# A change to a kernel

A Trainium2 kernel in Tile. Each change is traced through the code before it is run; then its result is given, and at the end why.

## The inputs

From the reference program:

~~~python
D_MODEL = 1024
BATCH = 1
SEQ = 1024
DEPTH = 1
GRID_W = 64
CTX_LEN = 256
N_BRANCH = 4
BRANCH_W = D_MODEL // 4
S5_GROUP = 16
S5_GROUPS = BRANCH_W // S5_GROUP
S5_STATE = 64
NA_HEAD_DIM = 64
NA_HEADS = BRANCH_W // NA_HEAD_DIM
NA_WIN_ROWS = 8
NA_WIN_COLS = 16
NA_SCALE = NA_HEAD_DIM ** -0.5
CONV_W = 3
CHUNK = 128
SGU_GROUPS = 4
SGU_GROUP_W = BRANCH_W // SGU_GROUPS
D_FF = 4 * D_MODEL
N_MOD = 6
EPS = 1e-6
NEG_INF = -1e30
N_SLOTS = 9
IN_W = N_SLOTS * BRANCH_W + N_BRANCH * D_MODEL
SPLIT_IDX = tuple(BRANCH_W * k for k in range(1, N_SLOTS + 1))
kernel_name = 'hybrid_diffusion_parallel_mixer'
_first_inputs = setup_inputs
_narrow_inputs = setup_inputs
~~~

The reference program's inputs, by name, type and shape:

~~~text
x: float32 [1, 1024, 1024]
c: float32 [1, 1024]
ctx: float32 [1, 256, 1024]
c_ctx: float32 [1024]
ada_w: float32 [1, 1024, 6144]
ada_b: float32 [1, 6144]
norm_g: float32 [1, 2, 1024]
final_g: float32 [1024]
w_in: float32 [1, 1024, 6400]
w_branch: float32 [1, 4, 256, 1024]
w_out: float32 [1, 1024, 1024]
s5_lam_re: float32 [1, 2, 16, 64]
s5_lam_im: float32 [1, 2, 16, 64]
s5_log_dt: float32 [1, 2, 16]
s5_b_re: float32 [1, 2, 16, 64, 16]
s5_b_im: float32 [1, 2, 16, 64, 16]
s5_c_re: float32 [1, 2, 16, 16, 64]
s5_c_im: float32 [1, 2, 16, 16, 64]
s5_d: float32 [1, 256]
s5_glu_w: float32 [1, 256, 256]
s5_glu_b: float32 [1, 256]
na_rpb: float32 [1, 4, 15, 31]
conv_w: float32 [1, 3, 256]
sgu_ln_g: float32 [1, 256]
sgu_ln_b: float32 [1, 256]
sgu_w: float32 [1, 4, 128, 128]
sgu_b: float32 [1, 4, 128]
w_ff1: float32 [1, 1024, 4096]
w_ff2: float32 [1, 4096, 1024]
~~~

## The kernel

This version passes the check below. Parts that the changes do not touch are left out, as marked.

~~~python
import math
from contextlib import ExitStack
import numpy as np
import concourse.bass as bass
import concourse.tile as tile
from concourse import mybir
from concourse.masks import make_identity
from concourse._compat import with_exitstack
F32 = mybir.dt.float32
F32R = mybir.dt.float32r
I32 = mybir.dt.int32
AF = mybir.ActivationFunctionType
# ... lines 13 to 17 left out
L = 1024
LC = 256
NK = 8
EPS = 1e-6
NEG = -1e30
MAGIC = 12582912.0
TWO_PI = 2.0 * math.pi
PI_LO = 3.1415925
def _parts(value, bits):
    out = []
    rest = value
    for b in bits:
        m, e = math.frexp(rest)
        p = math.ldexp(math.floor(m * (1 << b)), e - b)
        out.append(p)
        rest -= p
# ... lines 34 to 39 stand in the diff
LN2_PARTS = _parts(math.log(2.0), (11, 12))
@with_exitstack
def tile_backbone(ctx: ExitStack, tc: tile.TileContext, a: dict, out: bass.AP):
    nc = tc.nc
    V = nc.vector
    S = nc.scalar
    G = nc.gpsimd
    T = nc.tensor
    def pool(name, **kw):
        return tc.tile_pool(name=name, bufs=kw.pop("bufs", 1), **kw)
    def tt(o, x, y, op):
        V.tensor_tensor(out=o, in0=x, in1=y, op=op)
    def ts(o, x, s1, op0, s2=None, op1=None, eng=None):
        kw = {} if op1 is None else {"op1": op1}
        (eng or V).tensor_scalar(out=o, in0=x, scalar1=s1, scalar2=s2, op0=op0, **kw)
    def stt(o, x, s, y, op0, op1):
        V.scalar_tensor_tensor(out=o, in0=x, scalar=s, in1=y, op0=op0, op1=op1)
    def split(hi, lo, src):
        S.activation(hi, src, AF.Copy)
        tt(lo, src, hi.bitcast(F32), ALU.subtract)
    def mm3(acc, w, x, start, stop):
        T.matmul(acc, w[0], x[0], start=start, stop=False)
        T.matmul(acc, w[0], x[1], start=False, stop=False)
# ... lines 63 to 69 stand in the diff
    ones = const.tile([128, 128], F32, name="ones")
    V.memset(ones, 1.0)
    onec = ones[:, 0:1]
    sil = const.tile([128, NK, 2], F32, name="sil")
    ngt = const.tile([128, 2, NK], F32, name="ngt")
    fgt = const.tile([128, NK], F32, name="fgt")
    adab = const.tile([128, 6 * NK], F32, name="adab")
    mod0 = const.tile([128, 2, 2, NK], F32, name="mod0")
    modl = []
    for i in range(4):
        modl.append(const.tile([128, NK], F32, name=f"modl{i}"))
    ud = dram.tile([16, 16, 8, 160], F32, name="ud")
    yd = dram.tile([16, 16, 8, 128], F32, name="yd")
# ... lines 83 to 88 stand in the diff
        ts(y.bitcast(I32), y.bitcast(I32), -1, ALU.mult, 0x5F3759DF, ALU.add)
        yield
        for _ in range(3):
            tt(q, y, y, ALU.mult)
            yield
            stt(q, q, -0.5, v, ALU.mult, ALU.mult)
            yield
            stt(y, q, 1.5, y, ALU.add, ALU.mult)
            yield
    def rsqrt_table(y, v, q):
        V.reciprocal(y, v)
        S.activation(y, y, AF.Sqrt)
        tt(q, y, y, ALU.mult)
        stt(q, q, -0.5, v, ALU.mult, ALU.mult)
        stt(y, q, 1.5, y, ALU.add, ALU.mult)
    def rsqrt(y, v, q, beside=()):
        for _ in rsqrt_steps(y, v, q):
            next(beside, END) if beside else None
    def fexp(o, x, t1, t2, ti):
        ts(t1, x, 1.0 / math.log(2.0), ALU.mult, MAGIC, ALU.add)
        yield
        ts(t1, t1, -MAGIC, ALU.add)
        yield
        stt(t2, t1, -LN2_PARTS[0], x, ALU.mult, ALU.add)
        yield
        stt(t2, t1, -LN2_PARTS[1], t2, ALU.mult, ALU.add)
        yield
        stt(t2, t1, -LN2_PARTS[2], t2, ALU.mult, ALU.add)
        ts(t1, t1, -127.0, ALU.max, 127.0, ALU.min)
        yield
        ts(o, t2, 1.0 / 5040.0, ALU.mult, 1.0 / 720.0, ALU.add)
        ts(t1, t1, 127.0, ALU.add)
        yield
        V.tensor_copy(ti, t1)
        for n in (120.0, 24.0, 6.0, 2.0, 1.0, 1.0):
            tt(o, o, t2, ALU.mult)
            yield
            ts(o, o, 1.0 / n, ALU.add)
            if n == 120.0:
                ts(ti, ti, 23, ALU.logical_shift_left)
# ... lines 129 to 131 left out
    def together(*chains):
        chains = list(chains)
        while chains:
            chains = [c for c in chains if next(c, END) is not END]
    def load_chunk(src, dma=None):
        raw = wpool.tile([128, 1024], F32, tag="raw", name="raw")
        (dma or nc.sync).dma_start(raw, src)
        return raw
    def load_w(src, shape):
        raw = load_chunk(src)
        hi = wpool.tile([128, 1024], F32R, tag="whi", name="whi")
        lo = wpool.tile([128, 1024], F32R, tag="wlo", name="wlo")
        split(hi, lo, raw)
        pat = dict(k=shape)
        return (hi.rearrange("p (k c) -> p k c", **pat), lo.rearrange("p (k c) -> p k c", **pat))
    def w_in(chunk):
        return load_w(a["w_in"][chunk], 8)
    right = ExitStack()
    P_al = right.enter_context(pool("p_al", side="right"))
    P_y = right.enter_context(pool("p_y", bufs=2, side="right", reuse_waits="tile"))
    alh = P_al.tile([128, NK, L], F32R, name="alh")
    all_ = P_al.tile([128, NK, L], F32R, name="all")
    psS = ExitStack()
    pq = psS.enter_context(tc.tile_pool(name="psS", bufs=1, space=PSUM, reuse_waits="tile"))
# ... lines 156 to 159 left out
    def ps_mm():
        return pp.tile([128, 512], F32, tag="mm", name="mm")
    def ps_t():
        return pp.tile([128, 512], F32, tag="t", name="pt")
    def ps_s():
        return pp.tile([128, 1024], F32, tag="s", name="sc", bufs=1)
    P_r = ExitStack()
    acp = P_r.enter_context(pool("p_ac", side="right"))
    ach = acp.tile([128, NK, LC], F32R, name="ach")
    acl = acp.tile([128, NK, LC], F32R, name="acl")
    P_v = ExitStack()
    pv = P_v.enter_context(pool("p_v"))
    vtok = pv.tile([128, 10, 256], F32, name="vtok")
    kctx = [pv.tile([128, LC], F32R, name=f"kctx{h}") for h in range(4)]
# ... lines 174 to 194 stand in the diff
        q = st.tile([128, ntile], F32, name=f"{tagp}_q")
        ts(v, ss, 1.0 / D, ALU.mult, EPS, ALU.add)
        if table:
            rsqrt_table(y, v, q)
        else:
            rsqrt(y, v, q, beside)
        return y
    def diag(st, y, t, bufs=2):
        dg = st.tile([128, 128], F32, tag="dg", name="dg", bufs=bufs)
        ts(dg, ident, y[:, t : t + 1], ALU.mult)
        return dg
    def bcast_rows(st, y, n, ps):
        rb = ps()
        for t in range(n):
            T.matmul(rb[:, t * 128 : (t + 1) * 128], ones, diag(st, y, t), start=True, stop=True)
        return rb
    def s5_params(prm):
        names = "dt z0 z1 t1 t2 mg den cr ci a0 a1 b0 b1".split()
        q = {n: s5p.tile([128, 16], F32, name=f"s5_{n}") for n in names}
        ti = s5p.tile([128, 16], I32, name="s5_ti")
        yield from fexp(q["dt"], ld, q["t1"], q["t2"], ti)
# ... lines 216 to 219 left out
        def angle(i, t1, t2):
            ts(t1, q["z1"], 1.0 / TWO_PI, ALU.mult, 0.25 * i, ALU.add)
            yield
            ts(t1, t1, MAGIC, ALU.add)
            yield
            ts(t1, t1, -MAGIC, ALU.add)
            yield
            x = q["z1"]
            for p in PI_PARTS:
                stt(t2, t1, -p, x, ALU.mult, ALU.add)
                yield
                x = t2
            if i:
                ts(t2, t2, 0.5 * math.pi, ALU.add)
                yield
            ts(sc[:, i], t2, -PI_LO, ALU.max, PI_LO, ALU.min)
        def den():
# ... lines 237 to 241 left out
            V.reciprocal(q["den"], q["den"])
        r8 = s5p.tile([128, 16], F32, name="r8")
        def magnitude():
            yield from fexp(q["mg"], q["z0"], q["t1"], q["t2"], ti)
# ... lines 246 to 260 left out
        def powers():
# ... lines 262 to 266 left out
            for n in (1, 2, 4):
                br = pwr[:, n : n + 1].to_broadcast([128, n, 16]) if n > 1 else pwr[:, 1:2]
                bi = pwi[:, n : n + 1].to_broadcast([128, n, 16]) if n > 1 else pwi[:, 1:2]
                t0, t1 = ta[:, 0, :n], ta[:, 1, :n]
# ... lines 271 to 289 left out
        def phasors():
            steps = [(sc[:, 1], sc[:, 0])] + [(e1r[:, i], e1i[:, i]) for i in range(2)] + [(epr[:, i], epi[:, i]) for i in range(8)]
# ... lines 292 to 300 left out
        def scale():
            yield
            ts(q["dt"], pwr[:, 1], -1.0, ALU.add)
            tt(q["b0"], pwi[:, 1], li, ALU.mult)
            yield
            tt(q["cr"], q["dt"], lr, ALU.mult)
            tt(q["ci"], pwi[:, 1], lr, ALU.mult)
            yield
            tt(q["cr"], q["cr"], q["b0"], ALU.add)
            tt(q["dt"], q["dt"], li, ALU.mult)
            yield
            tt(q["cr"], q["cr"], q["den"], ALU.mult)
            tt(q["ci"], q["ci"], q["dt"], ALU.subtract)
            yield
            tt(q["ci"], q["ci"], q["den"], ALU.mult)
# ... lines 316 to 350 left out
    class Norm:
# ... lines 352 to 356 left out
        def square(self, k):
            sq = st.tile([128, 512], F32, tag="sqa" if k == 0 else "sq", name="sq", bufs=1 if k == 0 else 2)[:, : self.n]
            if self.eng is G:
                G.tensor_tensor(out=sq, in0=self.src(k), in1=self.src(k), op=ALU.mult)
            else:
                S.activation(sq, self.src(k), AF.Square)
            self.sqs.append(sq)
        def add(self, eng=None):
            (eng or self.eng).tensor_tensor(out=self.sqs[0], in0=self.sqs[0], in1=self.sqs.pop(1), op=ALU.add)
        def sums(self, ks=range(NK), eng=None):
# ... lines 367 to 370 left out
        def total(self):
            for i, v in enumerate(self.sqs):
                for t in range(self.ntile):
                    T.matmul(self.ss[:, t : t + 1], v[:, t * 128 : (t + 1) * 128], onec,
                             start=(i == 0 and t == 0), stop=(i == 1 and t == self.ntile - 1))
        def rstd(self, beside=()):
            self.y = finish_rstd(st, self.ss[:, : self.ntile], self.ntile, self.tagp, beside=beside)
        def diags(self):
            self.dgs = [diag(st, self.y, t, 4) for t in range(self.ntile)]
        def spread(self):
            self.rb = self.ps()[:, : self.n]
            for t, dg in enumerate(self.dgs):
                T.matmul(self.rb[:, t * 128 : (t + 1) * 128], ones, dg, start=True, stop=True)
# ... lines 384 to 386 left out
    def x_mod(nrm, c0, ks, between=None):
        def scale(k):
            stt(nrm.src(k), nrm.src(k), mod0[:, 0, 1, k : k + 1], nrm.rb, ALU.mult, ALU.mult)
        scale(ks[0])
        for i, k in enumerate(ks):
# ... lines 392 to 395 left out
            hi, lo = alh[:, k, c0 : c0 + 512], all_[:, k, c0 : c0 + 512]
# ... lines 397 to 399 left out
    def c_mod(ks):
        rb = n1.rb
        def scale(k):
            stt(xc(k), xc(k), mod0[:, 1, 1, k : k + 1], rb, ALU.mult, ALU.mult)
# ... lines 404 to 410 left out
    class ModGroup:
# ... lines 412 to 435 left out
        def flip(self):
# ... lines 437 to 439 left out
            ks = slice(2 * g, 2 * g + 2)
# ... lines 441 to 443 left out
    def proj(w, half, ps=ps_mm):
        acc = ps()
# ... lines 446 to 450 left out
        acc = ps_mm()
# ... lines 452 to 454 left out
    def k_stacks(acc, n, dst):
        for h in range(2):
            src = acc[64 * h : 64 * h + 64, :n]
            hi = dst(h)[64 * h : 64 * h + 64]
            lo = dst(h)[64 - 64 * h : 128 - 64 * h]
# ... lines 460 to 523 left out
        for nm, src in (("r", wr), ("i", wi)):
# ... lines 525 to 551 left out
        xs = []
# ... lines 553 to 579 left out
        V.tensor_tensor_scan(out=flat(xr), data0=flat(rt), data1=flat(pr_), initial=0.0, op0=ALU.mult, op1=ALU.add)
        V.tensor_tensor_scan(out=flat(xi), data0=flat(rt), data1=flat(pi_), initial=0.0, op0=ALU.mult, op1=ALU.add)
# ... lines 582 to 598 left out
        py = ps_t()
# ... lines 600 to 608 left out
    def token_major(slot, hi, lo):
        for b in range(2):
            raw = load_chunk(a["w_in"][2 * slot + b])
            cs = slice(b * 128, (b + 1) * 128)
            split(hi[:, :, cs], lo[:, :, cs], raw.rearrange("p (k c) -> p k c", k=8))
    def token_tiles(x, t0, n, hi, lo, emit, dst0):
        accs = [ps_mm() for _ in range(n // 2)]
        for k in range(NK):
            for t in range(n):
# ... lines 618 to 620 left out
                first, last = k == 0 and t % 2 == 0, k == NK - 1 and t % 2 == 1
# ... lines 622 to 624 left out
        for i, acc in enumerate(accs):
            emit(dst0 + 2 * i, acc)
    xl = (alh, all_)
# ... lines 628 to 636 left out
    def bank(tag):
# ... lines 638 to 643 left out
    def v_step(x, accs, t0, n, k):
        for t in range(n):
            o = accs[t // 2][:, (t % 2) * 256 : (t % 2) * 256 + 256]
            xs = slice((t0 + t) * 128, (t0 + t + 1) * 128)
            first, last = k == 0 and t % 2 == 0, k == NK - 1 and t % 2 == 1
# ... lines 649 to 653 left out
        xs = slice(512 * half, 512 * half + 512)
# ... lines 655 to 657 left out
    def split_w(raw, eng=G):
        hi = wpool.tile([128, 1024], F32R, tag="whi", name="whi")
        lo = wpool.tile([128, 1024], F32R, tag="wlo", name="wlo")
        S.activation(hi, raw, AF.Copy)
        eng.tensor_tensor(out=lo, in0=raw, in1=hi.bitcast(F32), op=ALU.subtract)
# ... lines 663 to 667 left out
        eng.tensor_tensor(out=vwl[:, :, cs], in0=raw.rearrange("p (k c) -> p k c", k=8), in1=vwh[:, :, cs].bitcast(F32), op=ALU.subtract)
    def warm(n):
        for _ in range(n):
            T.matmul(wb[:, :128], ones, ones, start=True, stop=True)
    def v(k):
        return lambda: v_step(xl, b_v, 4 * cur, 4, k)
# ... lines 674 to 695 left out
        for _ in range(7):
# ... lines 697 to 768 left out
        for _ in prm_steps:
# ... lines 770 to 783 left out
            kt = st.tile([128, LC], F32, tag="sq", name="kt", bufs=2)
# ... lines 785 to 789 left out
    pp = psA.enter_context(tc.tile_pool(name="psA", bufs=3, space=PSUM, reuse_waits="tile"))
    P_s5 = ExitStack()
    s5 = P_s5.enter_context(pool("p_s5", reuse_waits="tile"))
    P_r.close()
    P_cs = ExitStack()
    cs = P_cs.enter_context(pool("p_cs", side="right", reuse_waits="tile"))
    done = {}
    def sgu():
# ... lines 798 to 803 left out
        vs = cs.tile([128, 8, 256], F32, name="vs")
        st6 = cs.tile([128, 8, 6], F32, name="st6")
        mv = cs.tile([128, 8, 2], F32, name="mv")
        rs = cs.tile([128, 8], F32, name="sgrs")
# ... lines 808 to 817 left out
        for t0 in (0, 4):
# ... lines 819 to 880 left out
    def s5_tail(s5):
# ... lines 882 to 902 left out
        nxt = load_y(0, 0)
        yield
        yield
        for blk in range(2):
            for half in range(2):
                y, u = nxt
                if (blk, half) != (1, 1):
                    nxt = load_y(blk + half, 1 - half)
# ... lines 911 to 936 left out
    def attention(at):
# ... lines 938 to 942 left out
        for pair in range(2):
            ks = [at.tile([128, L], F32R, tag=f"ks{h}", name=f"ks{h}") for h in range(2)]
# ... lines 945 to 962 left out
            for half in range(2):
                acc = proj(w, half)
                xs = slice(half * 512, half * 512 + 512)
                for h in range(2):
                    src = acc[64 * h : 64 * h + 64, :]
                    for d in range(2):
                        ds = slice(64 * d, 64 * d + 64)
# ... lines 970 to 979 left out
            def scores(i):
# ... lines 981 to 985 left out
                for h in range(2):
# ... lines 987 to 1001 left out
                    V.tensor_tensor_reduce(
                        out=e[:, 256 : 256 + nb], in0=sc[:, 256 : 256 + nb],
                        in1=bt[h][:, bias0 : bias0 + nr].rearrange("p s c -> p (s c)"),
                        scale=1.0, scalar=m[:, 0:1], op0=ALU.add, op1=ALU.max, accum_out=m[:, 1:2])
# ... lines 1006 to 1048 left out
            for i in range(8):
                nxt = scores(i + 1) if i < 7 else None
# ... lines 1051 to 1056 left out
    def side():
# ... lines 1058 to 1061 left out
        with pool("p_st", reuse_waits="tile") as st5:
            yield from s5_tail(st5)
        with pool("p_att", reuse_waits="tile") as at:
            yield from attention(at)
        P_v.close()
    def wb_load(gp, br, dq):
        hi = gp.tile([128, 2, 256], F32R, tag=f"gwh{br % 2}", name=f"gwh{br}")
        lo = gp.tile([128, 2, 256], F32R, tag=f"gwl{br % 2}", name=f"gwl{br}")
        raw = wpool.tile([128, 1024], F32, tag="raw", name="raw")
# ... lines 1071 to 1074 left out
    def gates(gp, branches, first, last):
        wyc = {}
        late = None
        def merge(br, y, d, half, sg, pm, new, end):
            ds = slice(d % 2 * 128, d % 2 * 128 + 128)
# ... lines 1080 to 1093 left out
        for d in range(NK):
# ... lines 1095 to 1097 left out
            for bi, (br, y) in enumerate(branches):
                w = w_in(18 + 8 * br + d)
                for half in range(2):
# ... lines 1101 to 1107 left out
                    late = (br, y, d, half, sg, pm, first and bi == 0, bi == len(branches) - 1)
# ... lines 1109 to 1118 left out
    def mods(gp):
        def load(mi, qr, i):
            raw = gp.tile([128, 2, 256], F32, tag="mraw", name="mraw", bufs=2)
            G.dma_start(raw, a["ada2"][mi, i * 256 : (i + 1) * 256, qr * 256 : (qr + 1) * 256].rearrange("(k p) c -> p k c", p=128))
            return raw
        todo = [(mi, qr, i) for mi in range(4) for qr in range(4) for i in range(4)]
        nxt = load(*todo[0])
        for n, (mi, qr, i) in enumerate(todo):
            raw = nxt
            if n + 1 < len(todo):
                nxt = load(*todo[n + 1])
            if i == 0:
                macc = gp.tile([128, 256], F32, tag="macc", name="mlacc", bufs=1)
                ts(macc, raw[:, 0], sil[:, 0, 0:1], ALU.mult)
            else:
                stt(macc, raw[:, 0], sil[:, 2 * i, 0:1], macc, ALU.mult, ALU.add)
            stt(macc, raw[:, 1], sil[:, 2 * i + 1, 0:1], macc, ALU.mult, ALU.add)
            yield
            if i < 3:
                continue
            pc = ps_t()
            for q in range(2):
                T.matmul(pc[:, q : q + 1], macc[:, q * 128 : (q + 1) * 128], onec, start=True, stop=True)
            c0 = 2 * qr
            tt(modl[mi][:, c0 : c0 + 2], pc[:, :2], adab[:, 16 + 8 * mi + c0 : 18 + 8 * mi + c0], ALU.add)
            if mi == 2 and qr == 3:
                stt(modl[2], modl[2], 1.0, ngt[:, 1], ALU.add, ALU.mult)
    chain = side()
    def weave(main, *others):
        left = [0.0] * len(others)
        for _ in main:
            for i, (gen, rate) in enumerate(others):
                left[i] += rate
                while left[i] >= 1.0:
                    left[i] -= 1.0
                    next(gen, END)
    weave(conv(), (chain, R_CONV))
    weave(sgu(), (chain, R_CONV))
    P_cs.close()
    with pool("p_g1", side="right", reuse_waits="tile") as gp:
        mod_steps = mods(gp)
        weave(gates(gp, ((2, done["conv"]), (3, done["sgu"])), True, None), (chain, R_G1), (mod_steps, R_MODS))
        y0 = late_y(gp, 0)
        weave(gates(gp, ((0, y0),), False, None), (chain, R_G1), (mod_steps, R_MODS))
        for gen in (chain, mod_steps):
            for _ in gen:
                pass
    P_m = ExitStack()
    mp = P_m.enter_context(pool("p_m", reuse_waits="tile"))
    mh = mp.tile([128, NK, L], F32R, name="mh")
    ml = mp.tile([128, NK, L], F32R, name="ml")
    with pool("p_g2", side="right", reuse_waits="tile") as gp:
        y1 = late_y(gp, 1)
        for _ in gates(gp, ((1, y1),), False, (mh, ml)):
# ... lines 1173 to 1307 stand in the diff
    def cols(v, k):
        return c(f(v).reshape(k, 128).T)
    w_in = f(inp["w_in"])[0]
    rpb = f(inp["na_rpb"])[0]
    pad = np.zeros((4, 15, 127), np.float32)
    pad[:, :, 48:79] = rpb
    toep = np.stack([pad[:, :, 63 - q : 127 - q] for q in range(64)], axis=1)
    rpbt = np.concatenate([toep[:, :, 1:15], toep[:, :, 0:14]], axis=1).reshape(4, 128, 14, 64)
    amask = np.zeros((128, 64), np.float32)
    for q in range(64):
        s = min(max(q - 8, 0), 48)
        m = np.full(64, NEG, np.float32)
# ... lines 1320 to 1322 left out
    ada = f(inp["ada_w"])[0]
    def dp(v):
        return c(np.moveaxis(f(v)[0], 1, 2).reshape((128, 16) + f(v).shape[4:]))
    d = {
        "xT": c(f(inp["x"])[0].T),
        "ctxT": c(f(inp["ctx"])[0].T),
        "cc": c(np.stack([cols(f(inp["c"])[0], 8), cols(inp["c_ctx"], 8)], axis=-1)),
        "ada01": c(ada[:, :2048].reshape(8, 128, 2, 4, 2, 128).transpose(3, 1, 0, 2, 4, 5).reshape(4, 128, 8, 512)),
        "ada2": c(np.moveaxis(ada[:, 2048:].reshape(1024, 4, 1024), 1, 0)),
        "adab": cols(f(inp["ada_b"])[0], 48),
        "ng": c(np.stack([cols(f(inp["norm_g"])[0, i], 8) for i in range(2)], axis=1)),
        "fg": cols(inp["final_g"], 8),
        "w_in": c(w_in.reshape(8, 128, 50, 128).transpose(2, 1, 0, 3).reshape(50, 128, 1024)),
# ... lines 1336 to 1342 stand in the diff
        "s5br": c(f(inp["s5_b_re"])[0].transpose(0, 2, 1, 3).reshape(128, 16, 16)),
        "s5bi": c(f(inp["s5_b_im"])[0].transpose(0, 2, 1, 3).reshape(128, 16, 16)),
        "s5cr": c(f(inp["s5_c_re"])[0].transpose(0, 3, 1, 2).reshape(128, 16, 16)),
        "s5ci": c(f(inp["s5_c_im"])[0].transpose(0, 3, 1, 2).reshape(128, 16, 16)),
        "s5d": cols(f(inp["s5_d"])[0], 2),
        "gluw": c(f(inp["s5_glu_w"])[0].reshape(2, 128, 256).transpose(1, 0, 2)),
        "glub": cols(f(inp["s5_glu_b"])[0], 2),
        "rpbt": c(rpbt),
        "amask": amask,
        "cw": c(f(inp["conv_w"])[0].reshape(3, 2, 128).transpose(2, 1, 0)),
        "lng": c(np.broadcast_to(f(inp["sgu_ln_g"])[0], (128, 256))),
        "lnb": c(np.broadcast_to(f(inp["sgu_ln_b"])[0], (128, 256))),
        "sguw": c(f(inp["sgu_w"])[0].transpose(2, 0, 1)),
        "sgub": c(np.repeat(f(inp["sgu_b"])[0].reshape(2, 2, 128), 64, axis=1).transpose(1, 0, 2)),
    }
    return d
def kernel(**inputs):
# ... lines 1360 to 1366 left out
    out = nc.dram_tensor("out_0", (D, L), F32, kind="ExternalOutput").ap()
# ... lines 1368 to 1370 left out
    return np.ascontiguousarray(r.results[0]["out_0"].T)[None]
~~~

## The check

Each version is built for the chip and then run in the instruction-level simulator with its race detector on. The run must end, and the outputs must be finite and agree with the reference within bounds. A version can fail by a data race, a semaphore race, a deadlock, NaN or inf, wrong values, a read of memory that it has not written, or a refusal by the build. The simulator fills memory that was never written with NaN and refuses most reads of bytes that still belong to an earlier tile. Tile gives a tile its slot at its first write; tiles of one tag take their slots in the order in which the code first writes them, while other ready work may be reordered; a deadlock over slots is found when the kernel is built.

## Change 1, to the kernel above

~~~diff
--- before.py
+++ after.py
@@ -34,6 +34,7 @@
     out.append(float(np.float32(rest)))
     return out
 PI_PARTS = _parts(TWO_PI, (9, 11, 11))
+PRO = 10
 R_CONV = 2
 R_G1 = 2.1
 R_MODS = 1.35
@@ -63,7 +64,8 @@
         T.matmul(acc, w[1], x[0], start=False, stop=stop)
     END = object()
     const = ctx.enter_context(pool("const"))
-    wpool = ctx.enter_context(pool("wpool", bufs=2))
+    P_w = ExitStack()
+    wpool = P_w.enter_context(pool("wpool", bufs=2, reuse_waits="tile"))
     dram = ctx.enter_context(tc.tile_pool(name="dscr", bufs=1, space=DRAM))
     ident = const.tile([128, 128], F32, name="ident")
     make_identity(nc, ident)
@@ -83,6 +85,9 @@
     kd = dram.tile([4, 128, 240], F32, name="kd")
     pmd = dram.tile([8, 128, 1024], F32, name="pmd")
     ysd = dram.tile([2, 128, 2, 1024], F32, name="ysd")
+    hld = dram.tile([128, NK, L], F32, name="hld")
+    m1d = dram.tile([PRO, 128, 512], F32, name="m1d")
+    hopd = [dram.tile([16, 128, 512], F32, name=f"hop{j}") for j in range(7)]
     def rsqrt_steps(y, v, q):
         ts(y.bitcast(I32), v.bitcast(I32), 1, ALU.logical_shift_right)
         yield
@@ -174,21 +179,20 @@
     P_prm = ExitStack()
     s5p = P_prm.enter_context(pool("p_prm"))
     run = {}
-    def sum_sq(sp, ss, x, k, n, eng):
-        nt = n // 128
+    def sum_sq(sp, x, k, eng, tag="sq", bufs=3):
+        sq = sp.tile([128, 512], F32, tag=tag, name="sq", bufs=bufs)
+        S.activation(sq, x, AF.Square)
         if k == 0:
-            run["sq"] = sp.tile([128, 512], F32, tag="sqa", name="sqa", bufs=1)
-            S.activation(run["sq"][:, :n], x, AF.Square)
-            return
-        sq = sp.tile([128, 512], F32, tag="sq", name="sq", bufs=2)
-        S.activation(sq[:, :n], x, AF.Square)
-        if k < NK - 1:
-            eng.tensor_tensor(out=run["sq"][:, :n], in0=run["sq"][:, :n], in1=sq[:, :n], op=ALU.add)
-            return
-        for i, v in enumerate((run["sq"], sq)):
-            for t in range(nt):
+            run["sq"] = sq
+        elif k < NK - 1:
+            eng.tensor_tensor(out=run["sq"], in0=run["sq"], in1=sq, op=ALU.add)
+        else:
+            run["last"] = sq
+    def sq_total(ss):
+        for i, v in enumerate((run["sq"], run["last"])):
+            for t in range(4):
                 T.matmul(ss[:, t : t + 1], v[:, t * 128 : (t + 1) * 128], onec,
-                         start=(i == 0 and t == 0), stop=(i == 1 and t == nt - 1))
+                         start=(i == 0 and t == 0), stop=(i == 1 and t == 3))
     def finish_rstd(st, ss, ntile, tagp, table=False, beside=()):
         v = st.tile([128, ntile], F32, name=f"{tagp}_v")
         y = st.tile([128, ntile], F32, name=f"{tagp}_y")
@@ -1173,135 +1177,487 @@
             pass
     right.close()
     psA.close()
+    tc_order = ExitStack()
+    tc_order.enter_context(tc.manual_schedule())
     right = ExitStack()
     P_hl = right.enter_context(pool("p_hl", side="right", reuse_waits="tile"))
-    hl = P_hl.tile([128, NK, L], F32, name="hl")
-    blh = P_hl.tile([128, NK, L], F32R, name="blh")
-    bll = P_hl.tile([128, NK, L], F32R, name="bll")
+    box = {"hl": P_hl.tile([128, NK, L], F32, tag="hl", name="hl")}
+    P_xa = right.enter_context(pool("p_xa", side="right", reuse_waits="tile"))
+    def x_op(pool_, j):
+        return [pool_.tile([128, 4, 512], F32R, tag=f"x{p}{j}", name=f"x{p}{j}") for p in "hl"]
+    xo = [x_op(P_xa, 0), x_op(P_xa, 1)]
+    fp = right.enter_context(pool("p_f1", side="right", reuse_waits="tile"))
     psB = ExitStack()
     pp = psB.enter_context(tc.tile_pool(name="psB", bufs=6, space=PSUM, reuse_waits="tile"))
+    T1s, T2s = slice(0, 512), slice(512, 1024)
     def ps_n():
         return pp.tile([128, 512], F32, tag="n", name="pn", bufs=2)
-    def second_norm(dp, ss, half):
-        xs = slice(half * 512, half * 512 + 512)
-        y = finish_rstd(dp, ss[:, :4], 4, f"rd{half}")
+    steps = []
+    todo = {}
+    WHERE = {0: (0, 0), 1: (0, 1), 2: (0, 0), 3: (1, 0), 4: "s3", 5: (0, 1), 6: (1, 1)}
+    READS = {4: ((0, 0), (1, 0)), 3: ((1, 0), (1, 1)), 2: ((0, 0), (1, 0)), 5: ((0, 0), (0, 1))}
+    def defer(n, f):
+        todo.setdefault(n, []).append(f)
+    def visits(us, js, sums=()):
+        vs = [dict(u=u, js=tuple(js), first=len(steps), pro=u < PRO, q={}, last={}) for u in us]
+        for j in js:
+            for v in vs:
+                if j != 4:
+                    v["last"][WHERE[j]] = len(steps) - 2
+                steps.append((v, j))
+        for v, at in zip(vs, sums):
+            for what, n in zip((4, 3, 2, 5), at):
+                if what in js or what in (2, 3):
+                    defer(v["first"] + n, lambda v=v, what=what: weight_sum(v, what))
+                    for qr in READS[what]:
+                        v["last"][qr] = max(v["last"].get(qr, 0), v["first"] + n)
+        return vs
+    everyone = []
+    for u in range(0, PRO, 2):
+        everyone += visits((u, u + 1), (0, 1))
+    for u in range(PRO):
+        everyone += visits((u,), (2, 3, 4, 5, 6), ((-5, -4, -3, -2),))
+    for u in range(PRO, 16):
+        everyone += visits((u,), range(7), ((-3, -2, -1, 0),))
+    for u in range(16, 28, 2):
+        everyone += visits((u, u + 1), range(7), ((-3, -2, -1, 2), (-1, 0, 1, 3)))
+    for u in (28, 30):
+        everyone += visits((u, u + 1), (0, 1, 2, 4, 6), ((-3, -2, -1, 0), (-1, 0, 1, 0)))
+    for u in (28, 30):
+        everyone += visits((u, u + 1), (3, 5), ((0, -3, -2, -1), (0, -2, -1, 0)))
+    def t_(tag, bufs, name=None, where=None):
+        return (where or fp).tile([128, 512], F32, tag=tag, name=name or tag, bufs=bufs)
+    fetches = {}
+    for qr in ((0, 0), (0, 1), (1, 0), (1, 1)):
+        users = [v for v in everyone if qr in v["last"]]
+        for i, v in enumerate(users):
+            n = v["first"] - 9
+            if i >= 3:
+                n = max(n, users[i - 3]["last"][qr])
+            fetches.setdefault(n, []).append((v, qr))
+    def fetch(n):
+        for v, (c, k) in fetches.pop(n, ()):
+            u = v["u"]
+            src = a["w_ff1"][2 * u + c] if u < 16 else a["w_ff2"][u - 16, c]
+            q = v["q"][c, k] = t_(f"q{c}{k}", 3, where=hp if c else fp)
+            nc.sync.dma_start(q, src[:, 512 * k : 512 * k + 512])
+    def weight_sum(v, what):
+        q = v["q"]
+        def add(o, x, y, op=ALU.subtract):
+            G.tensor_tensor(out=o, in0=x, in1=y, op=op)
+        if what == 4:
+            q["s3"] = t_("s3", 2, where=hp)
+            add(q["s3"], q[0, 0], q[1, 0])
+        elif what == 3:
+            add(q[1, 0], q[1, 0], q[1, 1], ALU.add)
+        elif what == 2:
+            add(q[0, 0], q[1, 0], q[0, 0])
+        else:
+            add(q[0, 1], q[0, 1], q[0, 0])
+    aops = {}
+    def prep(n):
+        v, j = steps[n]
+        hi = fp.tile([128, 512], F32R, tag="ah", name="ah", bufs=3)
+        lo = fp.tile([128, 512], F32R, tag="al", name="al", bufs=3)
+        split(hi, lo, v["q"][WHERE[j]])
+        aops[n] = (hi, lo)
+    live = {}
+    def product(n):
+        v, j = steps[n]
+        c = live.setdefault(v["u"], {})
+        name = "Z" if j == 1 or (v["pro"] and j == 0) else "Y" if j in (3, 5) else "X"
+        first = j in (0, 3) or (j == 1 and not v["pro"]) or (j == 2 and v["pro"])
+        if first:
+            c[name] = ps_mm()
+        bank = c[name]
+        hi, lo = aops.pop(n)
+        xh, xl = xo[j]
+        for k in range(4):
+            ks = slice(k * 128, k * 128 + 128)
+            T.matmul(bank, hi[:, ks], xh[:, k], start=first and k == 0, stop=False, skip_group_check=True)
+            T.matmul(bank, hi[:, ks], xl[:, k], start=False, stop=False, skip_group_check=True)
+            T.matmul(bank, lo[:, ks], xh[:, k], start=False, stop=k == 3, skip_group_check=True)
+    P_d = ExitStack()
+    dp = P_d.enter_context(pool("p_d", reuse_waits="tile"))
+    def second_scale(v, k, rb):
+        stt(v, v, modl[2][:, k : k + 1], rb, ALU.mult, ALU.mult)
+    def second_hi(v, k, x):
+        S.activation(x[0][:, k % 4], v, AF.Identity, bias=modl[1][:, k : k + 1])
+    def second_lo(v, k, x):
+        stt(x[1][:, k % 4], v, modl[1][:, k : k + 1], x[0][:, k % 4].bitcast(F32), ALU.add, ALU.subtract)
+    def first_half():
+        hl = box["hl"]
+        sq_total(box["ss"])
+        yield
+        y = finish_rstd(dp, box["ss"][:, :4], 4, "rd0")
         yield
         rb = bcast_rows(dp, y, 4, ps_n)
         yield
         for k in range(NK):
-            t1 = dp.tile([128, 512], F32, tag="t1", name="t1", bufs=2)
-            b = modl[1][:, k : k + 1]
-            hi = blh[:, k, xs]
-            stt(t1, hl[:, k, xs], modl[2][:, k : k + 1], rb, ALU.mult, ALU.mult)
-            S.activation(hi, t1, AF.Identity, bias=b)
-            stt(bll[:, k, xs], t1, b, hi.bitcast(F32), ALU.add, ALU.subtract)
-            yield
-    P_d = ExitStack()
-    dp = P_d.enter_context(pool("p_d", side="right", reuse_waits="tile"))
-    norm2 = []
-    for half in range(2):
-        xs = slice(half * 512, half * 512 + 512)
-        ss = ps_n()
-        for d in range(NK):
-            w = load_w(a["w_out"][d], 8)
-            acc = ps_mm()
-            for k in range(NK):
-                mm3(acc, (w[0][:, k], w[1][:, k]), (mh[:, k, xs], ml[:, k, xs]), k == 0, k == NK - 1)
-            xin = dp.tile([128, 512], F32, tag="xin", name="xin", bufs=2)
-            G.dma_start(xin, a["xT"][d * 128 : (d + 1) * 128, xs])
-            stt(hl[:, d, xs], acc, modl[0][:, d : d + 1], xin, ALU.mult, ALU.add)
-            sum_sq(dp, ss, hl[:, d, xs], d, 512, G)
-            for g in norm2:
-                next(g, END)
-                next(g, END)
-        norm2 = [second_norm(dp, ss, half)]
+            v = hl[:, k, T1s]
+            second_scale(v, k, rb)
+            second_hi(v, k, xo[k // 4])
+            if k:
+                second_lo(hl[:, k - 1, T1s], k - 1, xo[(k - 1) // 4])
+            yield
+        second_lo(hl[:, 7, T1s], 7, xo[1])
+        yield
+    outs = [(half, d) for half in range(2) for d in range(NK)]
+    w_raw = {}
+    w_split = {}
+    accs = {}
+    def w_load(i):
+        w_raw[i] = load_chunk(a["w_out"][outs[i][1]])
+    def w_prep(i):
+        hi = wpool.tile([128, 1024], F32R, tag="whi", name="whi")
+        lo = wpool.tile([128, 1024], F32R, tag="wlo", name="wlo")
+        split(hi, lo, w_raw.pop(i))
+        w_split[i] = tuple(w.rearrange("p (k c) -> p k c", k=8) for w in (hi, lo))
+    def out_evac(i):
+        half, d = outs[i]
+        xs = T2s if half else T1s
+        h = box["hl"][:, d, xs]
+        stt(h, accs.pop(i), modl[0][:, d : d + 1], xins.pop(i), ALU.mult, ALU.add)
+        nc.sync.dma_start(hld[:, d, xs], h)
+        sum_sq(dp, h, d, G)
+    xins = {}
+    def x_load(i):
+        half, d = outs[i]
+        xins[i] = dp.tile([128, 512], F32, tag="xin", name="xin", bufs=3)
+        nc.sync.dma_start(xins[i], a["xT"][d * 128 : (d + 1) * 128, T2s if half else T1s])
+    norm = None
+    w_load(0)
+    w_load(1)
+    w_prep(0)
+    x_load(0)
+    for i, (half, d) in enumerate(outs):
+        xs = T2s if half else T1s
+        acc = accs[i] = ps_mm()
+        w = w_split.pop(i)
+        for k in range(NK):
+            mm3(acc, (w[0][:, k], w[1][:, k]), (mh[:, k, xs], ml[:, k, xs]), k == 0, k == NK - 1)
+        if i:
+            out_evac(i - 1)
+        if i + 1 < len(outs):
+            x_load(i + 1)
+            w_prep(i + 1)
+        if i + 2 < len(outs):
+            w_load(i + 2)
+        if i == NK:
+            box["ss"] = ps_n()
+            norm = first_half()
+        if norm:
+            next(norm, END)
+            next(norm, END)
+        if i == len(outs) - 4:
+            for n in sorted(n for n in fetches if n < 0):
+                fetch(n)
+        if i == len(outs) - 1:
+            for _ in norm:
+                pass
+            for n in range(2):
+                prep(n)
+    out_evac(len(outs) - 1)
+    product(0)
+    box["ss"] = ps_n()
+    sq_total(box["ss"])
+    P_d.close()
     P_m.close()
-    NB = 16
-    with pool("p_f", reuse_waits="tile") as fp:
-        def ff1(w1, half, more=()):
-            xs = slice(half * 512, half * 512 + 512)
-            hh = fp.tile([128, 2, 512], F32R, tag=f"hh{half}", name=f"hh{half}", bufs=2)
-            hlw = fp.tile([128, 2, 512], F32R, tag=f"hlw{half}", name=f"hlw{half}", bufs=2)
-            for c in range(2):
-                acc = ps_mm()
-                w = w1[c]
-                for k in range(NK):
-                    mm3(acc, (w[0][:, k], w[1][:, k]), (blh[:, k, xs], bll[:, k, xs]), k == 0, k == NK - 1)
-                r = fp.tile([128, 512], F32, tag="r", name="r", bufs=3)
-                S.activation(r, acc, AF.Relu)
-                S.activation(r, r, AF.Square)
-                split(hh[:, c], hlw[:, c], r)
-                if more:
-                    next(more, END)
-                    next(more, END)
-            return hh, hlw
-        def ff2_weights(b):
-            w2 = []
-            for c in range(2):
-                raw = load_chunk(a["w_ff2"][2 * b + c])
-                hi = fp.tile([128, 1024], F32R, tag="w2h", name="w2h", bufs=3)
-                lo = fp.tile([128, 1024], F32R, tag="w2l", name="w2l", bufs=3)
-                split(hi, lo, raw)
-                w2.append((hi, lo))
-            return w2
-        def ff2(w2, h1, t0, n):
-            xs, hs = slice(t0, t0 + n), slice(t0 % 512, t0 % 512 + n)
+    P_w.close()
+    P_xb = ExitStack()
+    xbp = P_xb.enter_context(pool("p_xb", reuse_waits="tile"))
+    hp = P_xb.enter_context(pool("p_f2", reuse_waits="tile"))
+    xo += [x_op(xbp, j) for j in range(2, 7)]
+    def hid():
+        return t_("t", 6, where=hp)
+    def mtile():
+        return t_("m", 4)
+    def operand_hi(j, k, src):
+        S.activation(xo[j][0][:, k], src, AF.Copy)
+    def operand_lo(j, k, src, eng=None):
+        xh, xl = xo[j]
+        (eng or V).tensor_tensor(out=xl[:, k], in0=src, in1=xh[:, k].bitcast(F32), op=ALU.subtract)
+    def second_half():
+        hl = box["hl"]
+        y = finish_rstd(hp, box["ss"][:, :4], 4, "rd1")
+        dgs = hid()
+        for t in range(4):
+            ts(dgs[:, t * 128 : (t + 1) * 128], ident, y[:, t : t + 1], ALU.mult)
+        bd = hp.tile([128, 4], F32, name="bd")
+        tt(bd, modl[1][:, 4:8], modl[1][:, 0:4], ALU.subtract)
+        yield
+        rb = ps_n()
+        for t in range(4):
+            T.matmul(rb[:, t * 128 : (t + 1) * 128], ones, dgs[:, t * 128 : (t + 1) * 128], start=True, stop=True)
+        yield
+        t1 = {}
+        def v(k, half):
+            return hl[:, k, T2s if half else T1s]
+        def b2(k):
+            return modl[1][:, k + 4 : k + 5]
+        def late(k):
+            t2 = hid()
+            stt(t2, v(k + 4, 1), b2(k), t1[k], ALU.add, ALU.subtract)
+            operand_hi(2, k, t2)
+            operand_hi(3, k, t1[k])
+            operand_lo(3, k, t1[k], G)
+            t1[k] = t2
+        for k in range(4):
+            second_scale(v(k, 1), k, rb)
+            second_scale(v(k + 4, 1), k + 4, rb)
+            t1[k] = hid()
+            G.tensor_tensor(out=t1[k], in0=v(k, 1), in1=v(k, 0), op=ALU.subtract)
+            second_hi(v(k + 4, 1), k + 4, xo[5])
+            yield
+            if k:
+                operand_lo(2, k - 1, t1[k - 1])
+            second_lo(v(k + 4, 1), k + 4, xo[5])
+            late(k)
+            yield
+            if k:
+                stt(t1[k - 1], v(k + 3, 0), b2(k - 1), t1[k - 1], ALU.add, ALU.subtract)
+                operand_hi(6, k - 1, t1[k - 1])
+                operand_lo(6, k - 1, t1[k - 1], G)
+        operand_lo(2, 3, t1[3])
+        yield
+        stt(t1[3], v(7, 0), b2(3), t1[3], ALU.add, ALU.subtract)
+        operand_hi(6, 3, t1[3])
+        operand_lo(6, 3, t1[3], G)
+        t3 = {}
+        for k in range(4):
+            t3[k] = hid()
+            stt(t3[k], v(k + 4, 1), bd[:, k : k + 1], v(k, 1), ALU.add, ALU.subtract)
+            operand_hi(4, k, t3[k])
+            if k:
+                operand_lo(4, k - 1, t3[k - 1])
+            yield
+        operand_lo(4, 3, t3[3])
+        yield
+    def square(o, x):
+        S.activation(o, x, AF.Relu)
+        S.activation(o, o, AF.Square)
+    def square_v(x):
+        stt(x, x, 0.0, x, ALU.max, ALU.mult)
+    def save(j, u, x):
+        nc.sync.dma_start(hopd[j][u], x)
+    def padd(o, x, y, op=ALU.add):
+        G.tensor_tensor(out=o, in0=x, in1=y, op=op)
+    def after1(n, u, j, c, pro):
+        if j == 0:
+            c["m1"] = mtile()
+            S.activation(c["m1"], c["Z" if pro else "X"], AF.Copy)
+            if pro:
+                nc.sync.dma_start(m1d[u], c["m1"])
+        elif j == 1:
+            h = c["h11"] = hid()
+            if pro:
+                square(h, c["Z"])
+            else:
+                tt(h, c["Z"], c["m1"], ALU.add)
+                square_v(h)
+            save(0, u, h)
+        elif j in (2, 4):
+            m = c["u2" if j == 2 else "u3"] = mtile()
+            if pro:
+                tt(m, c["X"], c["m1"], ALU.add)
+            else:
+                S.activation(m, c["X"], AF.Copy)
+            if j == 4:
+                c["h22"] = hid()
+                defer(n, lambda: padd(c["h22"], m, c["m5"]))
+                defer(n + 1, lambda: (square(c["h22"], c["h22"]), save(5, u, c["h22"])))
+        elif j == 3:
+            c["m5"] = mtile()
+            S.activation(c["m5"], c["Y"], AF.Copy)
+            if pro:
+                c["h11"] = hid()
+                nc.sync.dma_start(c["h11"], hopd[0][u])
+        elif j == 5:
+            h = c["h12"] = hid()
+            tt(h, c["Y"], c["u2"], ALU.add)
+            if pro:
+                square(h, h)
+            else:
+                square_v(h)
+            def t3():
+                t = hid()
+                padd(t, c["h22"], h, ALU.subtract)
+                save(4, u, t)
+            def t1():
+                padd(h, h, c["h11"], ALU.subtract)
+                save(3, u, h)
+            def t2():
+                tt(c["h22"], c["h22"], h, ALU.subtract)
+                save(2, u, c["h22"])
+            def t4():
+                tt(c["h21"], c["h21"], c["h22"], ALU.subtract)
+                save(6, u, c["h21"])
+            for k, f in enumerate((t3, t1, t2, t4)):
+                defer(n + 1 + k, f)
+        else:
+            h = c["h21"] = hid()
+            if pro:
+                tt(h, c["X"], c["m1"], ALU.add)
+                square(h, h)
+            else:
+                square(h, c["X"])
+            save(1, u, h)
+    def after2(n, u, j, c):
+        d = 2 * (u % 4)
+        s1, s2 = modl[3][:, d : d + 1], modl[3][:, d + 1 : d + 2]
+        o11, o12, o21, o22 = (box["hl"][:, e, xs] for e in (d, d + 1) for xs in (T1s, T2s))
+        def part(bank, s, o, eng=None):
+            m = mtile()
+            S.activation(m, bank, AF.Copy, scale=s)
+            if eng:
+                eng.tensor_tensor(out=o, in0=o, in1=m, op=ALU.add)
+            else:
+                defer(n + 1, lambda: padd(o, o, m))
+        def whole(bank, s, o):
+            stt(o, bank, s, o, ALU.mult, ALU.add)
+        last = u >= 28
+        if j == 0:
+            part(c["X"], s1, o11)
+        elif j == 1:
+            whole(c["Z"], s1, o11)
+            if last:
+                defer(n + 2, lambda: norm_part(n + 2, d, 0))
+        elif j == 2:
+            part(c["X"], s1, o12)
+        elif j == 3:
+            part(c["Y"], s2, o22, V if last else None)
+            if last:
+                norm_part(n, d + 1, 1)
+        elif j == 4:
+            part(c["X"], s2, o22)
+        elif j == 5:
+            whole(c["Y"], s1, o12)
+            if last:
+                norm_part(n, d, 1)
+        else:
+            whole(c["X"], s2, o21)
+            if last:
+                norm_part(n, d + 1, 0)
+    done_parts = [0, 0]
+    def norm_part(n, d, half):
+        v = box["hl"][:, d, T2s if half else T1s]
+        sum_sq(hp, v, done_parts[half], V, "t", 6)
+        S.activation(v, v, AF.Copy, scale=fgt[:, d : d + 1])
+        done_parts[half] += 1
+        if done_parts[half] == NK:
+            last_norm(n, half)
+    def last_norm(n, half):
+        xs = T2s if half else T1s
+        ov = out.rearrange("(k p) t -> p k t", p=128)
+        c = {}
+        def total():
+            c["ss"] = ps_n()
+            sq_total(c["ss"])
+        def rstd():
+            c["y"] = finish_rstd(hp, c["ss"][:, :4], 4, f"rf{half}", True)
+            c["dg"] = hid()
+            for t in range(4):
+                ts(c["dg"][:, t * 128 : (t + 1) * 128], ident, c["y"][:, t : t + 1], ALU.mult)
+        def spread():
+            c["rb"] = ps_n()
+            for t in range(4):
+                sl = slice(t * 128, (t + 1) * 128)
+                T.matmul(c["rb"][:, sl], ones, c["dg"][:, sl], start=True, stop=True)
+            c["rs"] = hid()
+            S.activation(c["rs"], c["rb"], AF.Copy)
+        def scale(d, eng, queue):
+            v = box["hl"][:, d : d + 2, xs]
+            src = c["rs"] if eng is G else c["rb"]
+            eng.tensor_tensor(out=v, in0=v, in1=src.unsqueeze(1).to_broadcast([128, 2, 512]), op=ALU.mult)
+            queue.dma_start(ov[:, d : d + 2, xs], v)
+        if half:
+            total()
+            rstd()
+            spread()
+            for d, eng, queue in ((0, V, nc.sync), (2, G, nc.scalar), (4, V, nc.sync), (6, V, nc.sync)):
+                scale(d, eng, queue)
+        else:
+            defer(n + 1, total)
+            defer(n + 2, rstd)
+            defer(n + 3, spread)
+            for k in range(4):
+                defer(n + 4 + k // 2, lambda k=k: scale(2 * k, (G, V)[k % 2], nc.sync))
+    refills = []
+    def refill_task(j, q, kb):
+        raw = xo[j][1][:, q].bitcast(F32)
+        def load():
+            nc.sync.dma_start(raw, hopd[j][4 * kb + q])
+        def hi():
+            operand_hi(j, q, raw)
+        def lo():
+            operand_lo(j, q, raw)
+        return load, hi, lo
+    second = second_half()
+    one = fp.tile([128, 1], F32, name="one")
+    queue = []
+    waiting = []
+    pace = 0.0
+    N = len(steps)
+    for n in range(N + 1):
+        if n < N:
+            v, j = steps[n]
+            u = v["u"]
+            if n:
+                product(n)
+        if n:
+            w, i = steps[n - 1]
+            e = w["u"]
+            if e < 16:
+                after1(n, e, i, live[e], w["pro"])
+            else:
+                after2(n, e, i, live[e])
+            nxt = steps[n - 1 + 1 :]
+            if e in (15, 17 + 2, 23, 27):
+                kb = (e - 15) // 4
+                queue += [refill_task(i, q, kb) for q in range(4)]
+        if n < 2 * PRO:
+            if n:
+                next(second, END)
+            if n > 3:
+                next(second, END)
+        elif n == 2 * PRO:
+            for _ in second:
+                pass
+            box["hl"] = P_hl.tile([128, NK, L], F32, tag="hl", name="hl")
             for d in range(NK):
-                ds = slice(d * 128, d * 128 + 128)
-                acc = ps_mm()[:, :n]
-                for c in range(2):
-                    mm3(acc, (w2[c][0][:, ds], w2[c][1][:, ds]), (h1[0][:, c, hs], h1[1][:, c, hs]), c == 0, c == 1)
-                stt(hl[:, d, xs], acc, modl[3][:, d : d + 1], hl[:, d, xs], ALU.mult, ALU.add)
-                yield d
-        def last_norm(w2, h1, t0, n, end):
-            xs = slice(t0, t0 + n)
-            nt = n // 128
-            ss = ps_n()
-            for d in ff2(w2, h1, t0, n):
-                v = hl[:, d, xs]
-                sum_sq(fp, ss, v, d, n, V)
-                S.activation(v, v, AF.Copy, scale=fgt[:, d : d + 1])
-            y = finish_rstd(fp, ss[:, :nt], nt, f"rf{t0}", True)
-            rb = bcast_rows(fp, y, nt, ps_n)[:, :n]
-            rs = fp.tile([128, 512], F32, tag="r", name="rs", bufs=3)[:, :n]
-            S.activation(rs, rb, AF.Copy)
-            ov = out.rearrange("(k p) t -> p k t", p=128)
-            for i, d in enumerate(range(0, NK, 2)):
-                v = hl[:, d : d + 2, xs]
-                if end and i != 1:
-                    tt(v, v, rb.unsqueeze(1).to_broadcast([128, 2, n]), ALU.mult)
-                else:
-                    G.tensor_tensor(out=v, in0=v, in1=rs.unsqueeze(1).to_broadcast([128, 2, n]), op=ALU.mult)
-                (nc.scalar if end and i == 1 else nc.sync).dma_start(ov[:, d : d + 2, xs], v)
-        one = fp.tile([128, 1], F32, name="one")
-        S.activation(one, onec, AF.Sqrt)
-        for b in range(NB):
-            w1 = [load_w(a["w_ff1"][2 * b + c], 8) for c in range(2)]
-            if b == 0:
-                more = norm2[0]
-                h0 = ff1(w1, 0, more)
-                w2 = ff2_weights(b)
-                for _ in ff2(w2, h0, 0, 512):
-                    next(more, END)
-                P_d.close()
-                for _ in ff2(w2, ff1(w1, 1), 512, 512):
-                    pass
-                continue
-            h0 = ff1(w1, 0)
-            if b < NB - 1:
-                h1 = ff1(w1, 1)
-                w2 = ff2_weights(b)
-                for half, h in ((0, h0), (1, h1)):
-                    for _ in ff2(w2, h, half * 512, 512):
-                        pass
-            else:
-                w2 = ff2_weights(b)
-                last_norm(w2, h0, 0, 512, False)
-                h1 = ff1(w1, 1)
-                last_norm(w2, h1, 512, 256, False)
-                last_norm(w2, h1, 768, 256, True)
+                nc.sync.dma_start(box["hl"][:, d], hld[:, d])
+            S.activation(one, onec, AF.Sqrt)
+        if n < N and 2 * PRO - 2 <= n:
+            if n + 1 < N and steps[n + 1][0]["pro"] and steps[n + 1][1] == 2:
+                x = steps[n + 1][0]["u"]
+                live[x]["m1"] = mtile()
+                nc.sync.dma_start(live[x]["m1"], m1d[x])
+        if n + 2 < N:
+            prep(n + 2)
+        for f in todo.pop(n, ()):
+            f()
+        while n in todo:
+            for f in todo.pop(n):
+                f()
+        fetch(n)
+        if queue or waiting:
+            pace += 1.5 if n > 150 else 2
+            while pace >= 1.0:
+                pace -= 1.0
+                x = waiting.pop(0) if len(waiting) > 3 or (waiting and not queue) else None
+                if queue:
+                    waiting.append(queue.pop(0))
+                    waiting[-1][0]()
+                if x:
+                    x[1]()
+                    x[2]()
+    for n in sorted(todo):
+        for f in todo[n]:
+            f()
+    tc_order.close()
     right.close()
     psB.close()
+    P_xb.close()
 def _layout(inp):
     f = np.asarray
     c = np.ascontiguousarray
@@ -1336,7 +1692,7 @@
         "wbr": c(f(inp["w_branch"])[0].reshape(4, 2, 128, 4, 256).transpose(0, 3, 2, 1, 4).reshape(16, 128, 512)),
         "w_out": c(f(inp["w_out"])[0].reshape(8, 128, 8, 128).transpose(2, 1, 0, 3).reshape(8, 128, 1024)),
         "w_ff1": c(f(inp["w_ff1"])[0].reshape(8, 128, 32, 128).transpose(2, 1, 0, 3).reshape(32, 128, 1024)),
-        "w_ff2": c(f(inp["w_ff2"])[0].reshape(32, 128, 1024)),
+        "w_ff2": c(f(inp["w_ff2"])[0].reshape(4, 4, 2, 128, 4, 2, 128).transpose(0, 4, 5, 3, 2, 1, 6).reshape(16, 2, 128, 1024)),
         "s5lr": dp(inp["s5_lam_re"]),
         "s5li": dp(inp["s5_lam_im"]),
         "s5ld": c(np.broadcast_to(f(inp["s5_log_dt"])[0][:, None, :], (2, 64, 16)).reshape(128, 16)),
~~~

### Trace

1. Hunks in order.
 - Constant `PRO = 10`.
 - `wpool` moves into `P_w`.
 - DRAM `hld`, `m1d`, `hopd` are added.
 - `sum_sq` is split, with `sq_total` added.
 - The tail is rewritten under `tc.manual_schedule()`: pools `p_hl`, `p_xa`, `p_f1`, `psB`, `p_d`, `p_xb`, `p_f2`; tags `hl`, `x*`, `q00..q11` (3), `s3` (2), `ah`/`al` (3), `t` (6), `m` (4); seven products per `u`, deferred work and operand refills.
 - The `w_ff2` layout becomes (16, 2, 128, 1024).

2. Step numbering. The prologue has five pairs × 2 products × 2 = 20 steps. Ten visits × 5 gives 70, and six × 7 gives 112. Six pairs × 14 gives 196, two pairs × 10 gives 216, two pairs × 4 gives N = 224.

3. PSUM. `psB` has `mm` 6 and `n` 2, which is 8 banks. A pair holds X, Y, Z twice = 6. At a pair's end only the second visit's X bank is still unread when the next X is first written. Banks suffice.

4. SBUF in the last phase.
 - Large tiles: `hl` 32768, seven operands × 16384 = 114688, `q` 4×3×2048 = 24576, `ah`/`al` 12288, `m` 8192, `s3` 4096, `t` 12288. Sum 208896.
 - Printed constants: 512+512+64+64+32+192+128+128 = 1632. Small norm tiles add about 350.
 - Total is about 210900 against about 208 KiB. It fits on the printed tiles. Constants in omitted lines are not counted.

5. Is `hp` read before it is defined? The early fetch uses `where=hp if c else fp`. Visits with `c = 1` start at step 20, so n = 11, after `hp` exists. No early read.

6. Slots of the early fetches. `v["last"][WHERE[j]] = len(steps) - 2` gives, for tag `q00`, u0: -2, u1: -1, u2 (step 4): 2. With `n = v["first"] - 9` and, for i ≥ 3, `max(n, users[i - 3]["last"][qr])`:
 - u0 and u1: -9.
 - u2: -5.
 - u3: max(-5, -2) = -2.
 - u4: max(-1, -1) = -1.
 - u5: max(-1, 2) = 2.

 So five `q00` tiles have negative n. For `q01` the lasts are 0 and 1, so only u0, u1, u2 are negative, which fits three slots.

7. When are these fetched and read? `if i == len(outs) - 4:` (i = 12) runs every `fetch(n)` with n < 0. The formula assumes that `prep(0)` runs at n = -2 and `prep(1)` at -1, but both are called at `i == len(outs) - 1` (i = 15). Five first writes of a three-slot tag therefore stand before the first reader of tile 0. The fourth, `nc.sync.dma_start(q, ...)`, needs tile 0's slot, released only by `prep(0)`'s split.

8. Can that wait resolve in code order? Before the fetch at i = 12, `x_load(13)`, `w_prep(13)` and `w_load(14)` are issued. After it, at i = 13, `w_load(15)` is issued on the same sync queue, behind the blocked load. At i = 14 `w_prep(15)` does `S.activation(hi, raw, ...)` on that load's result. `prep(0)`'s activation stands later on ScalarE, a strict FIFO according to the Trainium skill's notes on engine queues. The chain is: q00 load of u3 → `prep(0)` → `w_prep(15)` → `w_load(15)` → queue behind the q00 load. It is a cycle. Moving the blocked load later would break it, but `tc_order.enter_context(tc.manual_schedule())` covers this region, read here as keeping code order.

9. Later fetches. For u19 (first F) tag `q11` waits for u16's product 6 prep at F-2 and is fetched at F-2, because `fetch(n)` follows `prep(n + 2)`. Its first reader is the sum at F. Tag `q01` for the second u31 is fetched at 216 and summed at 220. These close; only the negative group breaks its assumption.

10. `m` tiles. In the prologue's second part the next `m1` is loaded while the old one still awaits product 6. By then `u2`, `m5` and `u3` have had their last readers, so a slot is free. For `t`, the live set at the crowded point is h11, h22, h12, h21 and one difference, 5 of 6.

11. Refills after u = 15. With (15,0) at s, task group j ends at iteration s+4+2j at pace 2, while product (16,j) comes at s+7+2j. In time.

12. Refills after u = 27. (26,0) is step 182, so (27,j) is 183+2j, and groups are queued at iterations 184+2j. Here `pace += 1.5 if n > 150 else 2` gives 1.5. Loop i pops task i-4. By the end of iteration 203, twenty iterations give 30 loops, so tasks 1 to 26 are finished. Group 6 is tasks 25 to 28.

13. The final pairs use order `(0, 1, 2, 4, 6)`, so (28,6) is step 196+8 = 204. `product(204)` is traced before the refill loop of iteration 204, so q = 2 and 3 still have the old `xh`, while `xl` already holds the raw new values. Dependencies follow code order, so nothing orders this correctly. The products of u28, and of u29 for at least q = 3 unless the pace remainder covers it, go into `whole(c["X"], s2, o21)` finite and wrong. This is a second fault, visible only if the build succeeds.

14. `hl` is retiled at n = 20 after `second` is exhausted, and is reloaded from `hld`, written before `second_scale`. The residual values are right.

15. Ranking. The slot cycle of steps 7 and 8 comes first, when the kernel is built, and holds whenever code order is kept. If the scheduler could postpone the fourth `q00` load, the stale operand of step 13 would give wrong values. The forecast is a deadlock over the `q00` slots, with wrong values as the alternative.

Verdict before the run: it deadlocks (chance of passing: 6 in 100).

### Result

The version deadlocked.

~~~text
DeadlockException: Deadlock detected!
Tile q00_8290 (needed by I-8291, InstDMACopy from kernel.py::1243) is waiting for a slot of tag 'q00' (without tag= or offset=, a tile's tag is its name) of pool 'p_f1' (bufs=3); all of that tag's slots are held by q00_8278, q00_8280, q00_8286.
If the tiles on a line above must be live at the same time, raise bufs= for their tag or give some of them another tag.
  line 1724, in kernel: with tile.TileContext(nc) as tc:
~~~

## Trying a fix

Steps 6 to 8 hold: in the message, q00_8290 is u3's load; q00_8278, q00_8280 and q00_8286 belong to u0, u1 and u2. Loads due at -2 and -1 must follow `prep(0)` and `prep(1)`. Step 13's refill lag and an early overwrite of `run["sq"]` are mended too.

~~~diff
--- before.py
+++ after.py
@@ -1351,5 +1351,5 @@
             next(norm, END)
         if i == len(outs) - 4:
-            for n in sorted(n for n in fetches if n < 0):
+            for n in sorted(n for n in fetches if n < -2):
                 fetch(n)
         if i == len(outs) - 1:
@@ -1358,4 +1358,5 @@
             for n in range(2):
                 prep(n)
+                fetch(n - 2)
     out_evac(len(outs) - 1)
     product(0)
@@ -1578,5 +1579,5 @@
                 scale(d, eng, queue)
         else:
-            defer(n + 1, total)
+            defer(n, total)
             defer(n + 2, rstd)
             defer(n + 3, spread)
@@ -1642,5 +1643,5 @@
         fetch(n)
         if queue or waiting:
-            pace += 1.5 if n > 150 else 2
+            pace += 2
             while pace >= 1.0:
                 pace -= 1.0
~~~

Three `q00` loads stay early; the fourth and fifth follow the splits that free their slots. At pace 2 the last refill ends in iteration 199, before `product(204)`. `total` now runs in iteration 216, before step 216's `norm_part` replaces `run["sq"]` in iteration 217. No tile is added. What remains is the narrow SBUF total with left-out constants, and races or slot waits not seen in the recount. Chance of passing: 66 in 100.

The patched version passed the check.

The run confirms that the patched version passes; it was not run on a chip. The two `fetch` edits cure the slot cycle and add no more order than `bufs=3` requires. They give up the early issue of u3's and u4's loads; the pace edit gives up the slower refills after iteration 150. Neither that edit nor the `total` edit was run alone, so both rest on the recount. No further place to mend shows in the printed code.

## Why change 1 failed

The rule that decides the case is in the check's text: a tile gets its slot at its first write, and slots of a tag go out in the order of the code. Where the order of the code is kept, as the result fits for this region, a first write must therefore stand behind the release that it counts on if that release waits for work behind the write on its own queue, as in step 8. The step numbers give that order, but the early loop runs all negative numbers ahead of both preps. In the tail that the change replaced, each weight load was followed in the code by its own split.

On a chip. The build stops while the instructions are being ordered, so no program exists and nothing reaches a chip.

The trace in hindsight. The forecast named the failure and its cause. Steps 6 and 7 decided it. Step 9 is false in "prep at F-2 and is fetched at F-2": u16's product 6 is step F-2, `prep(n + 2)` handles it in iteration F-4, and the fetch is at F-4. Step 8 rested on a reading of `tc.manual_schedule()`; the result fits it.

Step 13's second fault recounts correctly, but no run showed it. In the patched version the 32nd loop runs before `product(204)`.

The trace missed a third fault, also shown by no run: half 0's `total`, deferred to iteration 217, would read a `run["sq"]` that half 1 had just replaced.

To carry over. When loads are scheduled by a computed step number and a prologue runs a range of those numbers at once, check that the release each load counts on is also issued there before it, tag by tag against `bufs`.
